# A change to a kernel

A Trainium2 kernel in raw Bass. Each change is traced through the code before it is run; then its result is given, and at the end why.

## The inputs

From the reference program:

~~~python
D_MODEL = 1024
BATCH = 1
SEQ = 512
DEPTH = 2
DEC_BATCH = 1
DEC_SEQ = 64
PAST_LEN = 256
CHUNK = 64
N_MIXERS = 2
N_LAYERS_A = (DEPTH + 1) // 2
N_LAYERS_B = DEPTH // 2
HEAD_DIM = 64
N_HEADS_A = 16
N_KV_A = 4
GQA_REP = N_HEADS_A // N_KV_A
N_IDX_HEADS = 8
IDX_DIM = 64
IDX_ROPE_DIM = 32
TOPK_CAP = 256
N_HEADS_B = 16
D_FF = -(-8 * D_MODEL // (3 * 256)) * 256
ROPE_THETA = 10000.0
QBLOCK = 128
EPS = 1e-6
FORGET_BIAS_MEAN = 3.0
A_WIDTHS = (N_HEADS_A * HEAD_DIM, N_KV_A * HEAD_DIM, N_KV_A * HEAD_DIM, N_IDX_HEADS * IDX_DIM, IDX_DIM, N_IDX_HEADS)
A_IN = sum(A_WIDTHS)
B_INNER = N_HEADS_B * HEAD_DIM
B_WIDTHS = (B_INNER, B_INNER, B_INNER, B_INNER, N_HEADS_B)
B_IN = sum(B_WIDTHS)
kernel_name = "dsa_fox_streaming_encoder_step"
_drawn_inputs = setup_inputs
def setup_inputs(seed: int = 0) -> dict:
    key = jax.random.key(seed)
    ks = jax.random.split(key, 24)
    def nrm(k, shape, s):
        return jax.random.normal(k, shape, jnp.float32) * s
    d = D_MODEL
    return {
        "x_prompt": nrm(ks[0], (BATCH, SEQ, d), 1.0),
        "x_sample": nrm(ks[1], (DEC_BATCH, DEC_SEQ, d), 1.0),
        "cache_a_k": nrm(ks[2], (N_LAYERS_A, DEC_BATCH, PAST_LEN, N_KV_A, HEAD_DIM), 1.0),
        "cache_a_v": nrm(ks[3], (N_LAYERS_A, DEC_BATCH, PAST_LEN, N_KV_A, HEAD_DIM), 1.0),
        "cache_a_kidx": nrm(ks[4], (N_LAYERS_A, DEC_BATCH, PAST_LEN, IDX_DIM), 1.0),
        "cache_b_k": nrm(ks[5], (N_LAYERS_B, DEC_BATCH, PAST_LEN, N_HEADS_B, HEAD_DIM), 1.0),
        "cache_b_v": nrm(ks[6], (N_LAYERS_B, DEC_BATCH, PAST_LEN, N_HEADS_B, HEAD_DIM), 1.0),
        "cache_b_logf": jax.nn.log_sigmoid(FORGET_BIAS_MEAN + nrm(ks[7], (N_LAYERS_B, DEC_BATCH, PAST_LEN, N_HEADS_B), 1.0)),
        "c_prompt": nrm(ks[8], (BATCH, d), 1.0),
        "c_sample": nrm(ks[9], (DEC_BATCH, d), 1.0),
        "w_ada": nrm(ks[10], (DEPTH, d, 6 * d), 0.5 * d ** -0.5),
        "b_ada": nrm(ks[11], (DEPTH, 6 * d), 0.01),
        "g_mix": 1.0 + nrm(ks[12], (DEPTH, d), 0.02),
        "g_ffn": 1.0 + nrm(ks[13], (DEPTH, d), 0.02),
        "w_in_a": nrm(ks[14], (N_LAYERS_A, d, A_IN), d ** -0.5),
        "w_out_a": nrm(ks[15], (N_LAYERS_A, N_HEADS_A * HEAD_DIM, d), (N_HEADS_A * HEAD_DIM) ** -0.5),
        "w_in_b": nrm(ks[16], (N_LAYERS_B, d, B_IN), d ** -0.5),
        "b_forget": FORGET_BIAS_MEAN + nrm(ks[17], (N_LAYERS_B, N_HEADS_B), 0.1),
        "w_out_b": nrm(ks[18], (N_LAYERS_B, B_INNER, d), B_INNER ** -0.5),
        "w_ffn_in": nrm(ks[19], (DEPTH, d, 2 * D_FF), d ** -0.5),
        "w_ffn_out": nrm(ks[20], (DEPTH, D_FF, d), D_FF ** -0.5),
        "w_ada_final": nrm(ks[21], (d, 2 * d), 0.5 * d ** -0.5),
        "b_ada_final": nrm(ks[22], (2 * d,), 0.01),
        "g_final": 1.0 + nrm(ks[23], (d,), 0.02),
    }
def setup_inputs(seed=0):
    import zlib
    import numpy as np
    out = dict(_drawn_inputs(seed))
    spreads = {}
    factors = {'cache_b_k': 4.822,
     'cache_b_v': 3.725,
     'cache_b_logf': 8.0,
     'b_ada': 3.345,
     'g_mix': 2.806,
     'g_ffn': 7.159,
     'b_ada_final': 4.275,
     'g_final': 3.028}
    for name, (base, spread) in spreads.items():
        noise = np.random.default_rng([zlib.crc32(name.encode()), seed]).standard_normal(out[name].shape)
        drawn = base * np.exp(spread * noise) if base else spread * noise
        out[name] = __import__('jax').numpy.asarray(drawn.astype(out[name].dtype))
    for name, factor in factors.items():
        out[name] = (out[name] * factor).astype(out[name].dtype)
    return out
~~~

## The kernel

This version passes the check below. Parts that the changes do not touch are left out, as marked.

~~~python
from contextlib import ExitStack
import numpy as np
import concourse.bass as bass
from concourse import mybir
from concourse.alu_op_type import AluOpType as ALU
F32 = mybir.dt.float32
F32R = mybir.dt.float32r
BF16 = mybir.dt.bfloat16
ACT = mybir.ActivationFunctionType
ds = bass.ds
P = 128
D = 1024
NP_, NS = 512, 64
TOK = NP_ + NS
# ... lines 15 to 18 left out
KT = D // P
NQT = NP_ // P
PAIRS = 8
# ... lines 22 to 37 left out
U_V = 7
U_Q = 9
# ... lines 40 to 43 left out
U_B = U_FG + 1
U_OB = U_B + 4 * PAIRS
U_F1 = U_OB + KT
# ... lines 47 to 56 left out
ACT_N0, ACT_N1, ACT_N2, ACT_OB, ACT_N3 = (KT * i for i in range(5))
def rope_of(u):
    return u if u < U_V else u - 2
def host_constants():
# ... lines 61 to 65 left out
    for half in (32, 16):
# ... lines 67 to 71 left out
        for h in range(2):
            for d in range(2 * half):
                row = 64 * h + d
                first = d < half
                perm[row + half if first else row - half, row] = 1.0
                cos[row] = np.cos(ang[:, d % half])
                sin[row] = np.sin(ang[:, d % half]) * (-1.0 if first else 1.0)
# ... lines 79 to 82 left out
def encoder_step(nc, i, o):
    ctx = ExitStack()
    with ctx:
# ... lines 86 to 90 left out
        act_hi = sb("act_hi", [P, KT, TOK], F32R)
        act_lo = sb("act_lo", [P, KT, TOK], F32R)
# ... lines 93 to 135 left out
        qo = sb("qo", [P, PAIRS, TOK])
# ... lines 137 to 217 left out
        mm_done = sem("mm_done")
# ... lines 219 to 227 left out
        y_done, f_done, acthi_done, act_ready = sem("y_done"), sem("f_done"), sem("acthi_done"), sem("act_ready")
# ... lines 229 to 239 left out
        pv_done, o_free = sem("pv_done"), sem("o_free")
# ... lines 241 to 259 left out
        def _(sp):
# ... lines 261 to 321 left out
            def out_loads(u0, w, kt, done=0):
                with sp.Fori(0, KT // 2 - done) as it:
                    for r in range(2):
                        w_load(u0 + 2 * done + r, w[:, ds((2 * it + 2 * done + r) * P, P)], kt, P, it, 2)
            def ffn_half_loads(layer, half, u0):
# ... lines 327 to 331 left out
                with sp.Fori(0, HT) as it:
                    tile(u0, it + t0, it, 2)
                out_loads(u0 + 2 * HT, wo[half * WCOL:(half + 1) * WCOL, :], HT)
# ... lines 335 to 352 left out
            sp.wait_ge(act_ready, ACT_N2 + KT)
# ... lines 354 to 373 left out
            w_load(U_B + 4, wb[:, P:2 * P], KT, P)
            sp.wait_ge(lf_dve, LF_CUM)
            sp.dma_start(cum_dram, cum[:, :]).then_inc(cum_out, 16)
            sp.wait_ge(cum_out, 16)
            bias_load(0, 0, guard=False)
            bias_load(1, 1, guard=False)
            kv_cache_load(1, 1, guard=False)
            for c in range(1, 4):
                w_load(U_B + 4 + c, wb[:, c * D + P:c * D + 2 * P], KT, P)
            with sp.Fori(0, PAIRS // 2 - 1) as it:
                for r in range(2):
                    pair = 2 * it + r + 2
                    for c in range(4):
                        w_load(U_B + 8 + 4 * r + c, wb[:, ds(pair * P + c * D, P)], KT, P, it, 8)
                        if c == 1:
                            bias_load(r, pair, it, 4 * (PAIRS + r) + 4)
                            kv_cache_load(r, pair, it, 4 * (PAIRS + r) + 4)
            out_loads(U_OB, i["w_out_b"][0], KT)
            ffn_half_loads(1, 0, U_F1)
            ffn_half_loads(1, 1, U_F1 + FFN_N)
            for j in range(10):
                h, t = j // 5, j % 5
                sp.wait_ge(y_free[j % 2], j // 2 + 1)
                dst = o["y_p"][0, t * P:(t + 1) * P, :] if t < 4 else o["y_s"][0]
                sp.dma_start(dst[:, h * 512:(h + 1) * 512], y_tok[0:P if t < 4 else NS, j, :]).then_inc(y_sent, 16)
            sp.wait_ge(out_sent, 16 * N_OUT_A)
            sp.wait_ge(kv_sent, 16 * 4 * PAIRS)
# ... lines 401 to 411 stand in the diff
                        pe.wait_ge(lin_free[u % 2], (per // 2) * it + u // 2)
                for p, t in steps:
                    if (p, t) == (1, 0):
                        pe.wait_ge(wlo_done, per * it + u + 1)
                    if ready is not None and p != 1:
                        have, base = ready[p // 2]
                        pe.wait_ge(have, base + t + 1)
                    w = (w_lo if p == 1 else w_hi)[:, u % 2, t * m:(t + 1) * m]
                    for h in range(2):
                        tok = slice(h * HALF, (h + 1) * HALF)
                        last = nc.tensor.matmul(lin[0:m, u % 2, h, 0:HALF], w, (lo if p == 2 else hi)[:, t, tok],
                                                start=(p == 0 and t == 0), stop=(p == 2 and t == kt - 1))
                if steps[-1] == (2, kt - 1):
                    last.then_inc(mm_done, 1)
            def after_norm(u, m, base):
                for p, v, cols in ((0, u, m), (1, u, m), (0, u + 1, P), (1, u + 1, P), (2, u, m), (2, u + 1, P)):
                    lin_part(v, 3 + p, KT, cols, act_hi, act_lo, ready=split_ready(base) if v == u else None)
            def split_ready(base):
                return (acthi_done, base), (act_ready, base)
            def linear(u, kt=KT, m=P, it=0, per=0, ready=None, hi=act_hi, lo=act_lo):
                lin_part(u, None, kt, m, hi, lo, it, per, ready)
            def t_use(n, it=0, per=0):
                if n >= 1:
                    pe.wait_ge(t_free, per * it + n)
            def ada_step(n, first=False):
                b, kt = n // KT, n % KT
# ... lines 438 to 521 left out
            linear(U_QI + 1)
            rope_perm(U_QI)
            linear(U_QI + 2)
# ... lines 525 to 534 left out
            linear(U_QI + 3)
            rope_perm(U_QI + 2)
            linear(U_K)
# ... lines 538 to 551 left out
            for j, u in enumerate((U_K + 1, U_V, U_V + 1, U_Q)):
                idx_unit(4 * j)
                lin_part(u, 0, KT, P, act_hi, act_lo)
                idx_unit(4 * j + 1)
                lin_part(u, 1, KT, P, act_hi, act_lo)
                idx_unit(4 * j + 2)
                lin_part(u, 2, KT, P, act_hi, act_lo)
# ... lines 559 to 575 left out
            for j in range(1, PAIRS):
                linear(U_Q + j)
# ... lines 578 to 583 left out
            def s_unit(k, par, n, it, per, qS, kS, ready, forget):
                for q, v in ready:
# ... lines 586 to 623 left out
            def pv_unit(k, n, pair, t, it, per, tper, pT, pTs, vS, split, so_col=0):
                pe.wait_ge(t_free, tper * it + t + 1)
                if k == 0 and pair >= 1:
                    pe.wait_ge(o_free, (per // 4) * it + pair)
# ... lines 628 to 691 left out
                    t = T_A + n
                    more = not (last_turn and n >= 6)
                    if more:
                        s_wait(n + 2, it)
                    ta_unit(n, t, it)
                    if more:
                        sa_unit(n + 2, it)
                    for j in ((n,) if n < 6 else (6, 7) if n == 6 else ()):
                        ada_chunk(j, it)
                    if n == 0:
                        pe.wait_ge(v_staged, it + 1)
                    pe.wait_ge(t2_free, 8 * it + n + 1)
                    pv_unit(k, n, r, t, it, 8, 9, pT_a, pTs_a, vS_a, False, 2 * P)
                pe.wait_ge(ada_row_done, it + 4)
                t_use(T_A + 8, it, 9)
                for c in range(4):
                    last = nc.tensor.transpose(T[:, c * P:(c + 1) * P], ada_row[:, c * P:(c + 1) * P], ident)
                last.then_inc(t_ready, 1)
            pe.wait_ge(lin_free[(U_OA - 1) % 2], free_count(U_OA - 1))
            pe.wait_ge(lin_free[(U_OA - 2) % 2], free_count(U_OA - 2))
            for n in range(2):
                s_wait(n, 0)
                sa_unit(n, 0)
            ada_transpose(2, T_ADA2)
            with pe.Fori(0, PAIRS // 2 - 1) as it:
                a_body(it, False)
# ... lines 718 to 726 stand in the diff
            def ffn_half(u0, act_base, hid_base):
                done = 0
                if act_base is not None:
                    after_norm(u0, P, act_base)
                    done = 1
                with pe.Fori(0, HT - done) as it:
                    for g in range(2):
                        linear(u0 + 2 * done + g, it=it, per=2)
                out_linear(u0 + 2 * HT, HT, ((hid_ready, hid_base),) * 2, hid_hi, hid_lo)
            out_linear(U_OA, KT, ((ohi_done, 0), (olo_done, 0)), act_hi, act_lo)
            norm_sums(1)
            ffn_half(U_F0, ACT_N1, 0)
            ffn_half(U_F0 + FFN_N, None, HT)
            norm_sums(2)
            after_norm(U_FG, 16, ACT_N2)
            pe.wait_ge(lfc_in, 16)
            t_use(T_LF)
            for t in range(2):
                last = nc.tensor.transpose(T[0:16, t * P:(t + 1) * P], lfc[:, t, :], ident)
            last.then_inc(t_ready, 1)
            def k_tokens(half, par, kp, t, it=0, tper=0, per=0):
                t_use(t + half, it, tper)
                if half == 0:
                    pe.wait_ge(lin_free[kp % 2], (per // 2) * it + free_count(kp))
                    for c in range(4):
                        last = nc.tensor.transpose(T[:, c * P:(c + 1) * P], kS_b[:, par, c * P:(c + 1) * P], ident)
# ... lines 753 to 756 left out
                    nc.tensor.transpose(T[:, (c + 1) * P:(c + 2) * P], kc_b[:, par, c, :], ident)
                nc.tensor.transpose(T[0:NS, 0:P], kS_b[:, par, NP_ + PAST:NK], ident).then_inc(t_ready, 1)
            def v_tokens(half, vp, t, it=0, tper=0, per=0):
                if half == 0:
                    pe.wait_ge(lin_free[vp % 2], (per // 2) * it + free_count(vp))
                t_use(t + half, it, tper)
                for c in (range(3) if half == 0 else (3, 4)):
                    w = P if c < 4 else NS
                    last = nc.tensor.transpose(T[0:w, (c % 3) * P:(c % 3 + 1) * P],
                                               vTb_b[:, c * P:c * P + w], ident)
                last.then_inc(t_ready, 1)
            linear(U_B + 1)
            linear(U_B + 2)
            k_tokens(0, 0, U_B + 1, T_B0)
            k_tokens(1, 0, U_B + 1, T_B0)
            pe.wait_ge(lf_dve, LF_DONE)
            t_use(T_LFO)
            for t in range(5):
                w = P if t < 4 else NS
                last = nc.tensor.transpose(T[0:w, t * 16:(t + 1) * 16], lb[:, t * P:t * P + w], ident[0:16, 0:16])
            last.then_inc(t_ready, 1)
            s_unit(0, 0, 32, 0, 8, qS_b[:, 0, :], kS_b[:, 0, :],
                   [(lin_free[U_B % 2], free_count(U_B)), (t_free, T_B0 + 2)], True)
            linear(U_B + 3)
            v_tokens(0, U_B + 2, T_B0 + 3)
            v_tokens(1, U_B + 2, T_B0 + 3)
            def b_ready(u, par, rnd, it, per):
# ... lines 784 to 789 stand in the diff
                    for k in range(4):
                        n = 32 + 4 * r + k
                        u = U_B + 4 * (r + 1) + k
# ... lines 793 to 798 stand in the diff
                            ready = []
                            if k2 == 0:
                                ready = b_ready(U_B + 4 * r2, r2 % 2, 1 + r2 // 2, it, 8)
                                ready.append((t_free, 26 * it + T_B + 13 * r + 9))
                            s_unit(k2, r2 % 2, n + 1, it, 8, qS_b[:, r2 % 2, :], kS_b[:, r2 % 2, :], ready, True)
# ... lines 804 to 809 stand in the diff
                                k_tokens(half, (r + 1) % 2, u - 1, T_B + 13 * r + 7, it, 26, 8)
                            if k == 3:
                                v_tokens(half, u - 1, T_B + 13 * r + 11, it, 26, 8)
                            lin_part(u, 1 + half, KT, P, act_hi, act_lo, it, 8)
# ... lines 814 to 820 stand in the diff
            norm_sums(4)
            for j in range(10):
                h, t = j // 5, j % 5
                w = P if t < 4 else NS
                pe.wait_ge(f_done, 4 * h + 4)
                if j >= 6:
                    pe.wait_ge(y_free[j % 2], (j - 6) // 2 + 1)
                for c in range(4):
                    last = nc.tensor.transpose(y_bank[j % 6][0:w, c * P:(c + 1) * P], fo[:, 4 * h + c, t * P:t * P + w], ident)
                last.then_inc(y_ready, 1)
        @block.scalar
        def _(act):
            A = nc.scalar.activation
            def split_hi(u, n, it=0, per=0):
                act.wait_ge(raw_in[u % 2], 16 * ((per // 2) * it + u // 2 + 1))
                if u >= 2:
                    act.wait_ge(mm_done, per * it + u - 1)
                A(w_hi[:, u % 2, 0:n], w_raw[:, u % 2, 0:n], ACT.Copy).then_inc(whi_done, 1)
            def halves(dst):
                return dst.rearrange("p (h t) -> p h t", h=2)
            act.wait_ge(cs_zero, 1)
            act.wait_ge(t_free, 1)
            A(cs_w[:, :, 0:2], vecs[:, 112:128].rearrange("p (s k) -> p k s", s=2), ACT.Silu).then_inc(cs_done, 1)
            def square(nz, m, it=0, per=0):
                if m >= 2 or per:
                    act.wait_ge(ssq_done, per * it + KT * nz + m)
                if nz >= 1 and m < 2:
# ... lines 848 to 850 left out
            def norm(nz, act_base, between=None):
# ... lines 852 to 854 left out
                if between is not None:
                    between()
                for kt in range(KT):
                    act.wait_ge(y_done, KT * nz + kt + 1)
                    dst = act_hi if act_base is not None else fo
                    for c0, c1, st in ((0, NP_, 0), (NP_, TOK, 1)):
                        last = A(dst[:, kt, c0:c1], fo[:, kt, c0:c1], ACT.Identity, bias=mods[:, SHIFT[nz] + kt, st:st + 1])
                    last.then_inc(acthi_done if act_base is not None else f_done, 1)
# ... lines 863 to 872 left out
            def raw_evac(u):
                r = rope_of(u)
                act.wait_ge(mm_done, u + 1)
# ... lines 876 to 885 left out
            def v_evac(u):
                act.wait_ge(mm_done, u + 1)
# ... lines 888 to 900 left out
            def token_major_evac(dst, cols, t0):
                act.wait_ge(t_ready, t0 + 1)
                A(dst[:, 0:4, cols], T[:, :].rearrange("p (t c) -> p t c", t=4), ACT.Copy).then_inc(t_free, 1)
                row = 4 if dst is kout else 6
# ... lines 905 to 944 left out
            nxt = {0: U_V, 1: U_V + 1, 2: U_Q, 3: U_Q + 1}
            for j in range(4):
                idx_relu(4 * j)
                split_hi(nxt[j], N)
# ... lines 949 to 999 left out
                else:
                    A(pT[:, 0, 0:(k + 1) * P], T[:, 0:(k + 1) * P], ACT.Copy).then_inc(t_free, 1)
            def a_body(it, last_turn):
                for n in range(8):
                    k, r = n % 4, n // 4
                    t = T_A + n
                    pair = ds(2 * it + r, 1)
                    pT_evac(k, t, n, it, 8, 9, pT_a)
                    if not (last_turn and n >= 6):
                        exp_unit((k + 2) % 4, n + 2, it, 8, pr_a, ps_a)
                    if k == 0:
                        act.wait_ge(so_ready, 2 * it + r + 1)
                        A(qo[:, pair, NP_:TOK], T[:, 2 * P:2 * P + NS].rearrange("p (a c) -> p a c", a=1), ACT.Copy)\
                            .then_inc(so_free, 1)
                    if k == 3:
                        act.wait_ge(pv_done, 8 * it + n + 1)
                        A(qo[:, pair, 0:NP_], O[:, :].rearrange("p (a c) -> p a c", a=1), ACT.Copy)\
                            .then_inc(o_free, 1)
                    if n == 6:
                        act.wait_ge(ada_used, KT * it + 4 * KT)
                        act.wait_ge(t_ready, 9 * it + T_A)
                        A(ada_row[:, :], adaO, ACT.Copy).then_inc(ada_row_done, 1)
            exp_unit(0, 0, 0, 8, pr_a, ps_a)
            exp_unit(1, 1, 0, 8, pr_a, ps_a)
            with act.Fori(0, PAIRS // 2 - 1) as it:
                a_body(it, False)
            a_body(PAIRS // 2 - 1, True)
# ... lines 1027 to 1035 stand in the diff
                    if more:
                        split_hi(u0 + r + 1, cols, it, per)
                    if nz is not None:
                        act.wait_ge(lin_free[(u0 + r) % 2], (per // 2) * it + free_count(u0 + r))
                        square(nz, r, it, per)
                with act.Fori(0, KT // 2 - 1) as it:
                    for r in range(2):
                        tile(r, it, 2, n)
                tile(KT - 2, 0, 0, n)
                tile(KT - 1, 0, 0, n_next, bool(n_next))
            def ffn_half(u0, hid_base, n_next, nz=None):
                def tile(j, u, it, per, n2=N):
                    split_hi(u + 1, N, it, per)
                    act.wait_ge(mm_done, per * it + u + 1)
                    if u != U_F0:
                        act.wait_ge(hid_ready, (per // 2) * it + hid_base + j)
                    A(halves(sg[:, :]), lin[:, u % 2, :, 0:HALF], ACT.Silu).then_inc(lin_free[u % 2], 1)
                    split_hi(u + 2, n2, it, per)
                    act.wait_ge(lin_free[(u + 1) % 2], (per // 2) * it + free_count(u + 1))
                    A(hid_hi[:, ds(it + j, 1), :], hf[:, :].rearrange("p (a c) -> p a c", a=1), ACT.Copy)\
                        .then_inc(hidhi_done, 1)
                tile(0, u0, 0, 0)
                with act.Fori(0, HT - 2) as it:
                    tile(1, u0 + 2, it, 2)
                tile(HT - 1, u0 + 2 * HT - 2, 0, 0, HT * P)
                out_stage(u0 + 2 * HT, HT * P, n_next, nz)
            act.wait_ge(out_sent, 16 * 6)
# ... lines 1063 to 1068 left out
            act.wait_ge(mm_done, U_FG + 1)
# ... lines 1070 to 1077 left out
            def q_evac(par, u, it=0, per=0):
                act.wait_ge(mm_done, per * it + u + 1)
                A(halves(qS_b[:, par, :]), lin[:, u % 2, :, 0:HALF], ACT.Copy).then_inc(lin_free[u % 2], 1)
            def v_evac_b(u, it=0, per=0):
                act.wait_ge(mm_done, per * it + u + 1)
                A(halves(vTb_b[:, :]), lin[:, u % 2, :, 0:HALF], ACT.Copy).then_inc(lin_free[u % 2], 1)
            def g_evac(par, u, it=0, per=0):
                act.wait_ge(mm_done, per * it + u + 1)
                A(halves(gsig[:, par, :]), lin[:, u % 2, :, 0:HALF], ACT.Exp, scale=-1.0).then_inc(lin_free[u % 2], 1)
            def k_tokens_evac(par, pair, t, sent, it=0, tper=0):
                act.wait_ge(t_ready, tper * it + t + 1)
                if sent is not None:
# ... lines 1090 to 1115 left out
            act.wait_ge(mm_done, U_B + 2)
            A(kS_b[:, 0, 0:HALF], lin[:, (U_B + 1) % 2, 0, 0:HALF], ACT.Copy)
            A(kS_b[:, 0, HALF:NP_], lin[:, (U_B + 1) % 2, 1, 0:NP_ - HALF], ACT.Copy)
            A(kS_b[:, 0, NP_ + PAST:NK], lin[:, (U_B + 1) % 2, 1, NP_ - HALF:HALF], ACT.Copy)\
                .then_inc(lin_free[(U_B + 1) % 2], 1)
            split_hi(U_B + 3, N)
            v_evac_b(U_B + 2)
            k_tokens_evac(0, 0, T_B0, None)
            split_hi(U_B + 4, N)
            act.wait_ge(t_ready, T_LFO + 1)
            A(lf_tok[:, 0:4, :], T[:, 0:64].rearrange("p (t c) -> p t c", t=4), ACT.Copy)
            A(lf_tok[0:NS, 4, :], T[0:NS, 64:80], ACT.Copy).then_inc(t_free, 1)
            act.wait_ge(t_free, T_LFO + 1)
            act.dma_start(o["b_lf_p"][0, 0].rearrange("(t p) h -> p t h", p=P), lf_tok[:, 0:4, :]).then_inc(out_sent, 16)
            act.dma_start(o["b_lf_s"][0, 0], lf_tok[0:NS, 4, :]).then_inc(out_sent, 16)
            act.wait_ge(cum_out, 16)
            act.wait_ge(out_sent, 16 * N_OUT_A)
            exp_unit(0, 32, 0, 8, pr_b, ps_b)
            g_evac(0, U_B + 3)
            v_tokens_evac(0, 0, T_B0 + 3)
            def b_body(it, last_turn):
                for r in range(2):
                    nxt = not (last_turn and r == 1)
                    for k in range(4):
                        n = 32 + 4 * r + k
                        u = U_B + 4 * (r + 1) + k
                        t = T_B + 13 * r + (0, 3, 5, 9)[k]
                        if not nxt:
# ... lines 1144 to 1150 stand in the diff
                            split_hi(u + 1, N, it, 8)
                            if k == 0:
                                q_evac(par2, u, it, 8)
                            if k == 2:
                                k_tokens_evac(par2, pair2, T_B + 13 * r + 7, 64 * (2 * it + r + 1), it, 26)
                                v_evac_b(u, it, 8)
                            if k == 3:
                                v_tokens_evac(par2, pair2, T_B + 13 * r + 11, it, 26)
                                g_evac(par2, u, it, 8)
# ... lines 1160 to 1166 stand in the diff
            ffn_half(U_F1, 2 * HT, N)
            ffn_half(U_F1 + FFN_N, 3 * HT, 0, 4)
            norm(4, None)
            for j in range(1, 10, 2):
                w = P if j % 5 < 4 else NS
                act.wait_ge(y_ready, j + 1)
                A(y_tok[0:w, j, :], y_bank[j % 6][0:w, :], ACT.Copy).then_inc(y_free[1], 1)
        @block.gpsimd
        def _(pool):
            TT, TS, CP = nc.gpsimd.tensor_tensor, nc.gpsimd.tensor_scalar, nc.gpsimd.tensor_copy
            def split_lo(u, n, it=0, per=0):
                pool.wait_ge(whi_done, per * it + u + 1)
                TT(w_lo[:, u % 2, 0:n], w_raw[:, u % 2, 0:n], w_hi[:, u % 2, 0:n].bitcast(F32), ALU.subtract)\
                    .then_inc(wlo_done, 1)
            nc.gpsimd.memset(cs_w[:, :, :], 0.0).then_inc(cs_zero, 1)
            nc.gpsimd.memset(ones[:, :], 1.0).then_inc(ones_done, 1)
            nc.gpsimd.memset(eps[:, :], EPS).then_inc(ones_done, 1)
            def sum_start(nz):
                if nz >= 1:
                    pool.wait_ge(ss_done, nz)
                nc.gpsimd.memset(ssq[:, :], 0.0).then_inc(ssq_done, 1)
            def sum_square(nz, m, it=0, per=0):
                pool.wait_ge(sq_done, per * it + KT * nz + m + 1)
                pool.wait_ge(ssq_done, per * it + KT * nz + m + 1)
                TT(ssq[:, :], ssq[:, :], sq[:, m % 2, :], ALU.add).then_inc(ssq_done, 1)
            sum_start(0)
            for kt in range(KT - 1):
                sum_square(0, kt)
            steps = [0]
            def rope(u):
# ... lines 1197 to 1201 left out
                TT(par, par, tables[:, 1, :], ALU.mult).then_inc(rope_step, 1)
                TT(raw, raw, tables[:, 0, :], ALU.mult).then_inc(rope_step, 1)
                steps[0] += 2
                pool.wait_ge(rope_step, steps[0])
# ... lines 1206 to 1210 left out
                else:
                    dst = qo[:, u - U_Q, :]
                TT(dst, raw, par, ALU.add).then_inc(rope_done, 1)
# ... lines 1214 to 1230 left out
            def stage_q(pair, it=0):
                if pair >= 1:
                    pool.wait_ge(s_done, 8 * it + 4 * (pair - 1) + 1)
                CP(qS_a[:, pair % 2:pair % 2 + 1, :], qo[:, ds(2 * it + pair, 1), :]).then_inc(q_staged, 1)
            def split_pair(r, it):
                pool.wait_ge(o_free, 2 * it + r + 1)
                pair = ds(2 * it + r, 1)
                CP(act_hi[:, pair, :], qo[:, pair, :]).then_inc(ohi_done, 1)
                pool.wait_ge(ohi_done, 2 * it + r + 1)
                TT(act_lo[:, pair, :], qo[:, pair, :], act_hi[:, pair, :].bitcast(F32), ALU.subtract).then_inc(olo_done, 1)
# ... lines 1241 to 1248 left out
            def out_stage(u0, n, n_next, nz=None):
                def tile(r, it, per, cols, more=True):
                    if more:
                        split_lo(u0 + r + 1, cols, it, per)
                    if nz is not None and r < KT - 1:
                        sum_square(nz, r, it, per)
                if nz is not None:
                    sum_start(nz)
                with pool.Fori(0, KT // 2 - 1) as it:
                    for r in range(2):
                        tile(r, it, 2, n)
                tile(KT - 2, 0, 0, n)
                tile(KT - 1, 0, 0, n_next, bool(n_next))
            def ffn_half(u0, n_next, nz=None):
                with pool.Fori(0, HT - 1) as it:
                    for g in range(2):
                        split_lo(u0 + g + 1, N, it, 2)
                split_lo(u0 + 2 * HT - 1, N)
                split_lo(u0 + 2 * HT, HT * P)
                out_stage(u0 + 2 * HT, HT * P, n_next, nz)
            pool.wait_ge(o_free, PAIRS)
            pool.wait_ge(out_sent, 16 * 6)
            out_stage(U_OA, N, N, 1)
            ffn_half(U_F0, N)
            ffn_half(U_F0 + FFN_N, KT * 16, 2)
            for c in range(5):
                split_lo(U_B + c, N)
            def b_body(it, last_turn):
                for r in range(2):
                    for k in range(4):
                        if not (last_turn and r == 1):
                            split_lo(U_B + 4 * (r + 1) + k + 1, N, it, 8)
# ... lines 1281 to 1286 stand in the diff
            ffn_half(U_F1, N)
            ffn_half(U_F1 + FFN_N, 0, 4)
        @block.vector
        def _(dve):
            V = nc.vector
            muls = [0]
            def tick(c):
                V.memset(cell[:, c:c + 1], 0.0)
            dve.wait_ge(const_in, 16)
            V.tensor_copy(ident_b[:, :], ident)
            V.tensor_copy(tri_b[:, :], tri)
            dve.wait_ge(t_ready, 1)
            V.tensor_copy(vecs[:, :], T[:, 0:P]).then_inc(t_free, 1)
            dve.wait_ge(t_ready, 2)
            V.tensor_copy(gains[:, :], T[:, 0:40]).then_inc(t_free, 1)
            for t in range(5):
                w = P if t < 4 else NS
                for h in range(2):
                    dve.wait_ge(t_ready, T_X + 2 * t + h + 1)
                    V.tensor_copy(x[:, 4 * h:4 * h + 4, t * P:t * P + w],
                                  T[:, :].rearrange("p (j c) -> p j c", j=4)[:, :, 0:w]).then_inc(t_free, 1)
            for h in range(2):
                dve.wait_ge(t_ready, T_KC + h + 1)
                V.tensor_copy(kT4[:, 2 * h:2 * h + 2, NP_:NP_ + PAST],
                              T[:, :].rearrange("p (g c) -> p g c", g=2)).then_inc(t_free, 1)
            dve.wait_ge(t_ready, T_KIC + 1)
            V.tensor_copy(kiT[:, NP_:NP_ + PAST], T[:, 0:PAST]).then_inc(t_free, 1)
# ... lines 1314 to 1330 left out
            def norm(nz, act_base, between=None):
                dve.wait_ge(root_done, nz + 1)
                V.reciprocal(rstd[:, :], root[:, 0:5]).then_inc(rstd_done, 1)
                if between is not None:
# ... lines 1335 to 1342 left out
                if act_base is None:
                    return
                for kt in range(KT):
                    dve.wait_ge(acthi_done, act_base + kt + 1)
                    for c0, c1, st, _ in parts:
                        last = V.scalar_tensor_tensor(act_lo[:, kt, c0:c1], fo[:, kt, c0:c1],
                                                      mods[:, SHIFT[nz] + kt, st:st + 1],
                                                      act_hi[:, kt, c0:c1].bitcast(F32), ALU.add, ALU.subtract)
                    last.then_inc(act_ready, 1)
# ... lines 1352 to 1386 left out
            def top_round(use, base, it):
# ... lines 1388 to 1390 left out
                dve.wait_ge(top_step, 2 * m * it + base + m)
# ... lines 1392 to 1395 left out
                dve.wait_ge(top_step, 2 * m * it + base + 2 * m)
# ... lines 1397 to 1479 left out
                                vecs[:, ds(16 * it + 48, 16)].rearrange("p (j c a) -> p j c a", j=4, a=1)
                                .broadcast_to([P, 4, 4, 2]), ALU.add).then_inc(t_free, 1)
            ada_mods(1, T_ADA1)
            u = U_Q + PAIRS - 1
            raw, par = rawb[:, rope_of(u) % 2, :], permb[:, rope_of(u) % 2, :]
            dve.wait_ge(lin_free[u % 2], free_count(u))
            V.tensor_tensor(par, par, tables[:, 1, :], ALU.mult).then_inc(ropev_step, 1)
            V.tensor_tensor(raw, raw, tables[:, 0, :], ALU.mult).then_inc(ropev_step, 1)
            dve.wait_ge(ropev_step, 12)
            dve.wait_ge(rope_done, rope_of(u))
            V.tensor_tensor(qo[:, PAIRS - 1, :], raw, par, ALU.add).then_inc(rope_done, 1)
            dve.wait_ge(rope_done, rope_of(u) + 1)
            dve.wait_ge(kdup_done, 2)
            dve.wait_ge(t_ready, T_V0 + 4)
            V.tensor_copy(qS_a[:, 0, :], qo[:, 0, :]).then_inc(q_staged, 1)
            stage_k(0)
            stage_v(0)
            max_unit(0, 0, 0, 8, pr_a, ps_a, bias_a, bias_as, S)
            max_unit(1, 1, 0, 8, pr_a, ps_a, bias_a, bias_as, S2)
            norm_unit(0, 0, 0, 8, pr_a, ps_a)
            ada_mods(2, T_ADA2)
            multiplier(1, T_ADA2)
            with dve.Fori(0, PAIRS // 2 - 1) as it:
                a_body(it, False)
            a_body(PAIRS // 2 - 1, True)
            dve.wait_ge(ohi_done, PAIRS)
# ... lines 1506 to 1516 stand in the diff
                        u = u0 + r
                        m = 2 * it + r
                        dve.wait_ge(mm_done, 2 * it + u + 1)
                        for h, c0, c1, st in ((0, 0, HALF, 0), (1, HALF, NP_, 0), (1, NP_, TOK, 1)):
                            dst = x[:, ds(m, 1), c0:c1].rearrange("p a c -> p (a c)")
                            last = V.scalar_tensor_tensor(dst, lin[:, u % 2, h, c0 - h * HALF:c1 - h * HALF],
                                                          mods[:, ds(m + gate, 1), st:st + 1].rearrange("p a c -> p (a c)"),
                                                          dst, ALU.mult, ALU.add)
                        last.then_inc(lin_free[u % 2], 1)
            def ffn_half(u0, hid_base, gate):
                with dve.Fori(0, HT) as it:
                    dve.wait_ge(mm_done, 2 * it + u0 + 2)
                    dve.wait_ge(lin_free[u0 % 2], it + free_count(u0))
                    V.tensor_tensor(hf[:, :].rearrange("p (h t) -> p h t", h=2), sg[:, :].rearrange("p (h t) -> p h t", h=2),
                                    lin[:, (u0 + 1) % 2, :, 0:HALF], ALU.mult).then_inc(lin_free[(u0 + 1) % 2], 1)
                    dve.wait_ge(hidhi_done, it + hid_base + 1)
                    V.tensor_tensor(hid_lo[:, ds(it, 1), :].rearrange("p a c -> p (a c)"), hf[:, :],
                                    hid_hi[:, ds(it, 1), :].rearrange("p a c -> p (a c)").bitcast(F32), ALU.subtract)\
                        .then_inc(hid_ready, 1)
                residual(u0 + 2 * HT, gate)
            residual(U_OA, 16)
            norm(1, ACT_N1)
            ffn_half(U_F0, 0, 40)
            ffn_half(U_F0 + FFN_N, HT, 40)
            for nz, bt in ((2, 3), (3, 5), (4, 6)):
                multiplier(nz, T_ADA[bt])
            norm(2, ACT_N2)
            steps = [0]
            def chain(ins):
                ins.then_inc(lf_dve, 1)
                steps[0] += 1
                dve.wait_ge(lf_dve, steps[0])
# ... lines 1549 to 1561 left out
            chain(V.scalar_tensor_tensor(lb[:, :], zb[:, :], 0.0, eb[:, :], ALU.min, ALU.subtract))
            assert steps[0] == LF_DONE
# ... lines 1564 to 1570 left out
            assert steps[0] == LF_CUM
            def k_evac(par, u, it=0, per=0):
                dve.wait_ge(mm_done, per * it + u + 1)
# ... lines 1574 to 1589 left out
            def b_body(it, last_turn):
                for r in range(2):
                    nxt = not (last_turn and r == 1)
                    for k in range(4):
# ... lines 1594 to 1596 left out
                        if not nxt:
# ... lines 1598 to 1600 left out
                            p2 = (r + (k == 3)) % 2
                            max_unit((k + 1) % 4, n + 1, it, 8, pr_b, ps_b, bias_b(p2), bias_bs(p2), S)
                        pT_evac(k, t + 1, n, it, 8, 26, pT_b, pTs_b)
                        if not (last_turn and r == 1 and k == 3):
                            norm_unit((k + 1) % 4, n + 1, it, 8, pr_b, ps_b)
                        pair = 2 * it + r
                        if k == 0:
                            gate_piece(r, 0, it)
                            dve.wait_ge(gsig_step, 12 * it + 6 * r + 2)
                            dve.wait_ge(t_ready, 26 * it + t + 3)
                            V.tensor_tensor(qo[:, ds(pair, 1), NP_:TOK].rearrange("p a c -> p (a c)"), T[:, 0:NS],
                                            gsig[:, r, NP_:TOK], ALU.mult).then_inc(t_free, 1)
                        gate_piece(r, k + 1, it)
                        if k == 3:
                            dve.wait_ge(gsig_step, 12 * it + 6 * r + 6)
                            dve.wait_ge(pv_done, 8 * it + n + 1)
                            V.tensor_tensor(qo[:, ds(pair, 1), 0:NP_].rearrange("p a c -> p (a c)"), O[:, :],
                                            gsig[:, r, 0:NP_], ALU.mult).then_inc(o_free, 1)
                        if nxt and k == 1:
                            k_evac(par2, u, it, 8)
                        if nxt and k == 3:
                            gate(par2, u, it, 8)
            dve.wait_ge(bk_in[0], 32)
            dve.wait_ge(out_sent, 16 * N_OUT_A)
            max_unit(0, 32, 0, 8, pr_b, ps_b, bias_b(0), bias_bs(0), S)
            norm_unit(0, 32, 0, 8, pr_b, ps_b)
            gate(0, U_B + 3)
# ... lines 1628 to 1634 stand in the diff
            ffn_half(U_F1 + FFN_N, 3 * HT, 88)
            norm(4, None)
            for j in range(0, 10, 2):
                w = P if j % 5 < 4 else NS
                dve.wait_ge(y_ready, j + 1)
                V.tensor_copy(y_tok[0:w, j, :], y_bank[j % 6][0:w, :]).then_inc(y_free[0], 1)
T_ADA = [T_ADA0, T_ADA1, T_ADA2] + [T_A + 9 * j + 8 for j in range(4)]
SHIFT = [0, 24, 48, 72, 96]
SCALE = [8, 32, 56, 80, 104]
GAIN = [0, 16, 8, 24, 32]
N_OUT_A = 8
LF_DONE, LF_CUM = 12, 16
KVC_ROUND = {U_B + 1: 1, U_B + 5: 1, U_B + 9: 2}
_INS = ["x_prompt", "x_sample", "cache_a_k", "cache_a_v", "cache_a_kidx", "cache_b_k", "cache_b_v", "cache_b_logf",
        "c_prompt", "c_sample", "w_ada", "b_ada", "g_mix", "g_ffn", "w_in_a", "w_out_a", "w_in_b", "b_forget",
        "w_out_b", "w_ffn_in", "w_ffn_out", "w_ada_final", "b_ada_final", "g_final"]
_OUTS = [("y_p", (1, 512, 1024)), ("y_s", (1, 64, 1024)),
         ("a_k_p", (1, 1, 512, 4, 64)), ("a_v_p", (1, 1, 512, 4, 64)), ("kidx_p", (1, 1, 512, 64)),
         ("b_k_p", (1, 1, 512, 16, 64)), ("b_v_p", (1, 1, 512, 16, 64)), ("b_lf_p", (1, 1, 512, 16)),
         ("a_k_s", (1, 1, 64, 4, 64)), ("a_v_s", (1, 1, 64, 4, 64)), ("kidx_s", (1, 1, 64, 64)),
         ("b_k_s", (1, 1, 64, 16, 64)), ("b_v_s", (1, 1, 64, 16, 64)), ("b_lf_s", (1, 1, 64, 16))]
def kernel(**inputs):
    import concourse.bacc as _bacc
    from concourse.bass_utils import run_bass_kernel_spmd as _run
    nc = _bacc.Bacc("TRN2", target_bir_lowering=False, num_devices=1)
    arrays, ins, outs = {}, {}, {}
    for name in _INS:
# ... lines 1662 to 1672 left out
~~~

## The check

Each version is built for the chip and then run in the instruction-level simulator with its race detector on. The run must end, and the outputs must be finite and agree with the reference within bounds. A version can fail by a data race, a semaphore race, a deadlock, NaN or inf, wrong values, a read of memory that it has not written, or a refusal by the build. The simulator fills memory that was never written with NaN and refuses most reads of bytes that still belong to an earlier tile.

## Change 1, to the kernel above

~~~diff
--- before.py
+++ after.py
@@ -401,11 +401,13 @@
             sp.wait_ge(y_sent, 16 * 10)
         @block.tensor
         def _(pe):
-            def lin_part(u, part, kt, m, hi, lo, it=0, per=0, ready=None):
+            def lin_part(u, part, kt, m, hi, lo, it=0, per=0, ready=None, some=None):
                 steps = [(p, t) for p in range(3) for t in range(kt)]
                 if part is not None:
                     a, b = ((0, 6), (6, 9), (9, 12), (0, 4), (4, 8), (8, 12))[part]
                     steps = steps[a * kt // 4:b * kt // 4]
+                if some is not None:
+                    steps = some
                 if steps[0] == (0, 0):
                     pe.wait_ge(whi_done, per * it + u + 1)
                     if u >= 2:
@@ -718,9 +720,9 @@
             a_body(PAIRS // 2 - 1, True)
             pe.wait_ge(t2_free, 4 * PAIRS)
             pe.wait_ge(t_free, T_ADA[6])
-            def out_linear(u0, kt, ready, hi, lo):
+            def out_linear(u0, kt, ready, hi, lo, rest=None):
                 for r in range(2):
-                    linear(u0 + r, kt, ready=ready if r == 0 else None, hi=hi, lo=lo)
+                    lin_part(u0 + r, None, kt, P, hi, lo, ready=ready if r == 0 else None, some=rest if r == 0 else None)
                 with pe.Fori(0, KT // 2 - 1) as it:
                     for r in range(2):
                         linear(u0 + 2 + r, kt, P, it, 2, None, hi, lo)
@@ -784,6 +786,9 @@
                 return [(lin_free[u % 2], (per // 2) * it + free_count(u)),
                         (lin_free[(u + 1) % 2], (per // 2) * it + free_count(u + 1)),
                         (bk_in[par], 32 * it * (per > 0) + 32 * rnd)]
+            OB_STEPS = [(p, t) for p in range(3) for t in range(KT - 1)]
+            def ob_early(c):
+                lin_part(U_OB, None, KT, P, act_hi, act_lo, ready=split_ready(ACT_OB), some=OB_STEPS[3 * c:3 * c + 3])
             def b_body(it, last_turn):
                 for r in range(2):
                     nxt = not (last_turn and r == 1)
@@ -793,6 +798,8 @@
                         t = T_B + 13 * r + (0, 3, 5, 9)[k]
                         if not nxt:
                             t = T_B + 13 * r + (0 if k == 0 else 1 + 2 * k)
+                        if not nxt and k >= 1:
+                            ob_early(2 * k - 1)
                         t_unit(k, 0, r, n, t, it, 8, 26, pr_b, ps_b)
                         if not (last_turn and r == 1 and k == 3):
                             k2, r2 = (k + 1) % 4, r + (k == 3)
@@ -804,6 +811,8 @@
                         t_unit(k, 1, r, n, t + 1, it, 8, 26, pr_b, ps_b)
                         if nxt:
                             lin_part(u, 0, KT, P, act_hi, act_lo, it, 8)
+                        else:
+                            ob_early(2 * k)
                         pv_unit(k, n, PAIRS + r, t + 1, it, 8, 26, pT_b, pTs_b, vS_b[:, r, :, :], True)
                         for half in range(2 if nxt else 0):
                             if k == 2:
@@ -814,7 +823,7 @@
             with pe.Fori(0, PAIRS // 2 - 1) as it:
                 b_body(it, False)
             b_body(PAIRS // 2 - 1, True)
-            out_linear(U_OB, KT, split_ready(ACT_OB), act_hi, act_lo)
+            out_linear(U_OB, KT, split_ready(ACT_OB), act_hi, act_lo, [(p, KT - 1) for p in range(3)])
             norm_sums(3)
             ffn_half(U_F1, ACT_N3, 2 * HT)
             ffn_half(U_F1 + FFN_N, None, 3 * HT)
@@ -1027,9 +1036,11 @@
             act.wait_ge(o_free, PAIRS)
             act.wait_ge(ohi_done, PAIRS - 1)
             A(act_hi[:, PAIRS - 1, :], qo[:, PAIRS - 1, :], ACT.Copy).then_inc(ohi_done, 1)
-            def split_o(pairs_done, base):
-                act.wait_ge(o_free, pairs_done)
-                for kt in range(KT):
+            def o_hi(first, end):
+                if first == 0:
+                    act.wait_ge(mm_done, U_OB)
+                act.wait_ge(o_free, PAIRS + end)
+                for kt in range(first, end):
                     A(act_hi[:, kt, :], qo[:, kt, :], ACT.Copy).then_inc(acthi_done, 1)
             def out_stage(u0, n, n_next, nz=None):
                 def tile(r, it, per, cols, more=True):
@@ -1144,7 +1155,11 @@
                             t = T_B + 13 * r + (0 if k == 0 else 1 + 2 * k)
                         par2 = (r + 1) % 2
                         pair2 = 2 * it + r + 1
+                        if not nxt and k == 0:
+                            o_hi(0, 3)
                         pT_evac(k, t, n, it, 8, 26, pT_b)
+                        if not nxt and k < 2:
+                            o_hi(3 * (k + 1), min(3 * (k + 2), KT - 1))
                         if not (last_turn and r == 1 and k == 3):
                             exp_unit((k + 1) % 4, n + 1, it, 8, pr_b, ps_b)
                         if nxt:
@@ -1160,7 +1175,7 @@
             with act.Fori(0, PAIRS // 2 - 1) as it:
                 b_body(it, False)
             b_body(PAIRS // 2 - 1, True)
-            split_o(2 * PAIRS, ACT_OB)
+            o_hi(KT - 1, KT)
             act.wait_ge(kv_sent, 16 * 4 * PAIRS)
             out_stage(U_OB, N, N, 3)
             norm(3, ACT_N3)
@@ -1281,6 +1296,9 @@
             with pool.Fori(0, PAIRS // 2 - 1) as it:
                 b_body(it, False)
             b_body(PAIRS // 2 - 1, True)
+            for kt in range(KT - 1):
+                pool.wait_ge(acthi_done, ACT_OB + kt + 1)
+                TT(act_lo[:, kt, :], qo[:, kt, :], act_hi[:, kt, :].bitcast(F32), ALU.subtract).then_inc(act_ready, 1)
             pool.wait_ge(o_free, 2 * PAIRS)
             pool.wait_ge(kv_sent, 16 * 4 * PAIRS)
             out_stage(U_OB, N, N, 3)
@@ -1506,11 +1524,6 @@
             dve.wait_ge(olo_done, PAIRS - 1)
             V.tensor_tensor(act_lo[:, PAIRS - 1, :], qo[:, PAIRS - 1, :], act_hi[:, PAIRS - 1, :].bitcast(F32),
                             ALU.subtract).then_inc(olo_done, 1)
-            def split_o(base):
-                for kt in range(KT):
-                    dve.wait_ge(acthi_done, base + kt + 1)
-                    V.tensor_tensor(act_lo[:, kt, :], qo[:, kt, :], act_hi[:, kt, :].bitcast(F32), ALU.subtract)\
-                        .then_inc(act_ready, 1)
             def residual(u0, gate):
                 with dve.Fori(0, KT // 2) as it:
                     for r in range(2):
@@ -1628,7 +1641,10 @@
             with dve.Fori(0, PAIRS // 2 - 1) as it:
                 b_body(it, False)
             b_body(PAIRS // 2 - 1, True)
-            split_o(ACT_OB)
+            dve.wait_ge(acthi_done, ACT_OB + KT)
+            dve.wait_ge(act_ready, ACT_OB + KT - 1)
+            V.tensor_tensor(act_lo[:, KT - 1, :], qo[:, KT - 1, :], act_hi[:, KT - 1, :].bitcast(F32), ALU.subtract)\
+                .then_inc(act_ready, 1)
             residual(U_OB, 64)
             norm(3, ACT_N3)
             ffn_half(U_F1, 2 * HT, 88)
~~~

### Trace

1. The hunks in the diff's order.
   - PE `lin_part` gains `some`, an explicit step list.
   - PE `out_linear` gains `rest`, used for the first unit only.
   - PE gets `OB_STEPS` (3 passes by 7 k-tiles) and `ob_early(c)`, three steps each on unit U_OB: `lin[:, U_OB%2]`, `w_hi`/`w_lo`, `act_hi`/`act_lo`.
   - `ob_early` is called in the last half turn, before the first `t_unit` when k >= 1 and after the second `t_unit` for every k.
   - The final `out_linear(U_OB...)` gets the rest, `(p, 7)` for p = 0, 1, 2.
   - ScalarE `split_o` becomes `o_hi(first, end)`, called in the last half turn and once after it; it writes `act_hi` and increments `acthi_done`.
   - GpSimd writes `act_lo` for kt 0 to 6 and increments `act_ready`.
   - VectorE loses `split_o` and keeps kt 7 only.

2. Do the split calls cover every step once? `not nxt` holds only for r = 1 of the Python-level last turn. The call order is k=0: c=0; k=1: c=1, 2; k=2: c=3, 4; k=3: c=5, 6. Seven calls of three steps make 21, the length of `OB_STEPS`. c=0 is (0,0),(0,1),(0,2); c=2 is (0,6),(1,0),(1,1); c=4 is (1,5),(1,6),(2,0); c=6 is (2,4),(2,5),(2,6). The rest adds the three t=7 steps, giving all 24.

3. Are the accumulation flags right? `start=(p == 0 and t == 0)` fires in c=0 for each h; `stop` and `last.then_inc(mm_done, 1)` fire only on (2,7), in the rest. One increment for the unit, as before. The Trainium skill's PSUM page says a first-flagged matmul clears the written bits of its bank and quadrants, and later ones add where bits are set. Both halves of the unit are started once each, and `lin_part` for the next unit, U_OB+1, goes to the other parity after the rest. The interleaved transposes, PV and score matmuls go to T, O and S by the printed names; ordinary half turns interleave open `lin` groups with transposes and PV matmuls too.

4. Is the `lin` slot free when c=0 writes? U_OB = U_B + 32, so its parity is that of U_B and of U_OB-2 = U_B+30, the V unit of pair 7. That unit is drained by `v_evac_b(u)` at k=2 of r=0, with `then_inc(lin_free[u % 2], 1)`. The (0,0) entry path carries the `whi_done` and `lin_free` waits with it=0, per=0, the values the old `linear(U_OB)` used. Other readers in r=1, `g_evac` and `gate` for U_B+31, belong to the opposite parity. No bank is shared with an unfinished reader.

5. Are the weights there? With it=3, r=0, k=3, `split_hi(u + 1, N, it, 8)` and the GpSimd `split_lo` name U_B+24+8 = U_OB. The wait at (0,0) needs `whi_done` U_OB+1, and (1,0), inside c=2, needs `wlo_done` U_OB+1. Overwriting `w_hi` for U_OB+2 waits for `mm_done` U_OB+1, which comes only with (2,7). Held long enough.

6. May `act_hi` be overwritten in r=1? Unit U_OB-1 is its last reader. `o_hi(0, 3)` opens with `act.wait_ge(mm_done, U_OB)`, U_OB units complete; the skill's TensorE page says matmuls complete in program order, so all reads have ended. Later `o_hi` calls follow on the same queue. For `act_lo`, GpSimd waits `acthi_done` 25 and up (ACT_OB = 24), and each of those increments comes after that `mm_done` wait. Both overwrites are ordered.

7. Is `qo` finished for pairs 0 to 6? The A phase leaves `o_free` at 8. Each B pair adds one at k=3 on VectorE, after the prompt columns; the sample columns were written at k=0 on the same queue. `o_hi(0,3)` waits 11, `o_hi(3,6)` waits 14, `o_hi(6,7)` waits 15, `o_hi(7,8)` waits 16. The `min(9, 7)` gives 7, so no tile is repeated or skipped. GpSimd inherits this order through `acthi_done`. VectorE meanwhile writes only `qo` pair 7.

8. Can the waits form a cycle? PE c=0 waits for `acthi_done` 25 to 27. ScalarE issues these before `pT_evac` of k=0, needing `mm_done` U_OB (already demanded by `g_evac` at r=0, k=3) and pair 2. PE c=1 needs 28 to 30: ScalarE issues them after `pT_evac` of k=0, whose transposes PE issued before c=1. PE c=2 needs 31: ScalarE first does `exp_unit(1)`, whose scores PE issued in k=0, then `pT_evac` of k=1, whose transposes precede c=2. The 15th `o_free` comes from pair 6, whose PV PE issued at r=0, k=3. Nothing asked for lies behind the waiting instruction.

9. And `act_ready`? c=4 needs 25, c=5 needs 26 to 28, c=6 needs 29 to 31. GpSimd has only `split_lo` work before its new loop, none in the last half turn, so it reaches the loop once U_OB's split is done. It then depends only on ScalarE. Its later `o_free` 16 wait stands after the loop. No cycle.

10. Could the two writers of `act_ready` mix? VectorE brought it to 24 in `norm(2)`; GpSimd's first increment follows `mm_done` U_OB, whose matmuls followed PE's wait for 24. SP's wait for 24 precedes its load of U_B+4, which those units consumed, so it too is past. VectorE's eighth increment waits `act_ready` 31, so every value from 25 to 32 has one source. `acthi_done` keeps one writer, ScalarE.

11. Are the operands legal? The GpSimd subtract uses `qo`, `act_hi` and `act_lo`, all allocated by `sb`, the same form as in `split_pair`; no PSUM operand appears. No buffer is added. For U_OA and the FFN, `rest` is None, so `lin_part` runs the same full list with the same ready pairs.

12. Removed waits: the old VectorE per-tile `acthi_done` waits are replaced by 32 for tile 7, and the rest's (0,7) waits `acthi_done` 32, (2,7) `act_ready` 32. The riskiest new access is the early overwrite of `act_hi`; `act.wait_ge(mm_done, U_OB)` closes it. The other delicate point, two writers of `act_ready`, is closed by `dve.wait_ge(act_ready, ACT_OB + KT - 1)`. No fault was found, so the forecast is a pass, with the omitted `s_unit` and `t_unit` bodies as the remaining uncertainty.

Verdict before the run: it passes the check (chance of passing: 89 in 100).

### Result

The version passed the check.

## Why change 1 passed

A near version deadlocked:

~~~text
DeadlockException: Deadlock detected!
simulate(): machine quiescent with 26 timeline(s) still parked — deadlock:
  core 0 I-10417: parked on SemWait { wait: SyncWait { sync_type: semaphore, id: 111, ant_name: Some("wlo_done"), wait_mode: sem_ge_reg, wait_value: None, wait_reg: Some("SP_tmp_549") }, receive_overhead_ns: 0 }
  core 0 I-5148: parked on SemWait { wait: SyncWait { sync_type: semaphore, id: 142, ant_name: Some("acthi_done"), wait_mode: sem_ge_imm, wait_value: Some(28), wait_reg: None }, receive_overhead_ns: 29 }
[cut]
~~~

From that version to this one:

~~~diff
--- before.py
+++ after.py
@@ -1156,7 +1156,9 @@
                         par2 = (r + 1) % 2
                         pair2 = 2 * it + r + 1
+                        if not nxt and k == 0:
+                            o_hi(0, 3)
                         pT_evac(k, t, n, it, 8, 26, pT_b)
-                        if not nxt and k < 3:
-                            o_hi((0, 3, 5)[k], (3, 5, KT - 1)[k])
+                        if not nxt and k < 2:
+                            o_hi(3 * (k + 1), min(3 * (k + 2), KT - 1))
                         if not (last_turn and r == 1 and k == 3):
                             exp_unit((k + 1) % 4, n + 1, it, 8, pr_b, ps_b)
~~~

The easiest place to break was the order between PE's early steps and ScalarE's `o_hi`. In the last half turn PE runs `ob_early(2 * k - 1)` before `t_unit(k, 0, ...)`. At k = 1 that is steps (0,3), (0,4), (0,5), waiting for `acthi_done` 28, 29, 30.

In the near version tiles 3 and 4 came from the k = 1 call, placed after `pT_evac(k, ...)`. That evacuation consumes the transposes of `t_unit` k = 1, which PE issues only after this `ob_early`. PE waits for 28, ScalarE waits for PE: the message shows an instruction parked on `acthi_done`, `wait_value: Some(28)`: PE's (0,3) step or GpSimd's subtract for tile 3, which waits for the same count. The SP wait on `wlo_done` is likely downstream.

Here `o_hi(3 * (k + 1), min(3 * (k + 2), KT - 1))` issues tiles 3 to 5 at k = 0, after a `pT_evac` whose transposes precede c = 1. Tile 6 follows the k = 1 `pT_evac`, whose transposes precede c = 2, the first use of 31.

The deciding rule comes from the code, confirmed by the message: the producer of a waited count must not stand, on its in-order queue, behind work the waiter issues later. The Trainium skill's PSUM page states the ScalarE queue is strict FIFO.

The trace in hindsight. The forecast was right. Step 8 decided it: it placed c = 1 against the `pT_evac` of k = 0 and c = 2 against that of k = 1, the pairing whose shift made the near version hang at 28. One detail of step 4 is false: `g_evac` and `gate` for U_B+31 are called under `nxt` at r = 0, k = 3, as step 8 says of `g_evac`, and not in r = 1. The opposite parity that step 4 rests on still holds, so its conclusion stands. The recounts agree: 21 early steps plus 3, `o_free` waits of 11, 14, 15 and 16, `act_ready` 25 to 32. The bodies of `s_unit` and `pT_evac` are partly left out and that of `t_unit` is not printed, so steps 3 and 8 took their banks and waits from names and call order; step 12 says so for `s_unit` and `t_unit`. The pass settles that doubt for the simulator; a chip run is not run.

To carry over. When matmul steps are moved ahead between other units of the same queue, list for each early step the count it waits for, and check that the producing engine reaches that increment without first needing a unit the waiting queue issues later.
